# A change to a kernel

A Trainium2 kernel in Tile for eight cores. Each change is traced through the code before it is run; then its result is given, and at the end why.

## The inputs

From the reference program:

~~~python
D_MODEL = 2048
BATCH = 1
SEQ = 256
DEPTH = 2
GRID_W = 64
CTX_LEN = 256
D_MIX = D_MODEL
D_CONV = D_MIX // 4
D_LRU = D_MIX // 4
HEAD_DIM = 128
N_Q_HEADS = (D_MIX // 2) // HEAD_DIM
N_KV_HEADS = 2
GQA_GROUP = N_Q_HEADS // N_KV_HEADS
D_ATTN = N_Q_HEADS * HEAD_DIM
D_KV = N_KV_HEADS * HEAD_DIM
CONV_WIDTH = 31
LRU_CONV_WIDTH = 4
LRU_BLOCKS = 8
LRU_BLOCK = D_LRU // LRU_BLOCKS
LRU_C = 8.0
WINDOW = 128
Q_BLOCK = 128
ROPE_BASE = 10000.0
EPS = 1e-6
OFF_LRU_X = 0
OFF_K = OFF_LRU_X + D_LRU
OFF_V = OFF_K + D_KV
OFF_MEM_END = OFF_V + D_KV
OFF_CONV_GLU = OFF_MEM_END
OFF_CONV_GATE = OFF_CONV_GLU + 2 * D_CONV
OFF_LRU_GATE = OFF_CONV_GATE + D_CONV
OFF_Q = OFF_LRU_GATE + D_LRU
OFF_ATTN_GATE = OFF_Q + D_ATTN
D_IN = OFF_ATTN_GATE + D_ATTN
kernel_name = "hybrid_conv_rglru_swa_prefix_dit"
_drawn_inputs = setup_float32
def setup_float32(seed: int = 0) -> dict:
    key = jax.random.key(0)
    ks = jax.random.split(key, 24)
    f32 = jnp.float32
    def nrm(k, shape, s):
        return jax.random.normal(k, shape, f32) * s
    a0 = jax.random.uniform(ks[20], (DEPTH, 2, D_LRU), f32, 0.9, 0.999)
    return {
        "x": nrm(ks[0], (BATCH, SEQ, D_MODEL), 1.0),
        "c": nrm(ks[1], (BATCH, D_MODEL), 1.0),
        "ctx": nrm(ks[2], (BATCH, CTX_LEN, D_MODEL), 1.0),
        "c_ctx": nrm(ks[3], (D_MODEL,), 1.0),
        "norm_g": 1.0 + nrm(ks[4], (DEPTH, D_MODEL), 0.02),
        "w_ada": nrm(ks[5], (DEPTH, D_MODEL, 3 * D_MODEL), 0.5 * D_MODEL ** -0.5),
        "b_ada": nrm(ks[6], (DEPTH, 3 * D_MODEL), 0.02),
        "w_in": nrm(ks[7], (DEPTH, D_MODEL, D_IN), D_MODEL ** -0.5),
        "dw_w": nrm(ks[8], (DEPTH, CONV_WIDTH, D_CONV), CONV_WIDTH ** -0.5),
        "dw_b": nrm(ks[9], (DEPTH, D_CONV), 0.02),
        "ln_g": 1.0 + nrm(ks[10], (DEPTH, D_CONV), 0.02),
        "ln_b": nrm(ks[11], (DEPTH, D_CONV), 0.02),
        "pw_w": nrm(ks[12], (DEPTH, D_CONV, D_CONV), D_CONV ** -0.5),
        "pw_b": nrm(ks[13], (DEPTH, D_CONV), 0.02),
        "lru_conv_w": nrm(ks[14], (DEPTH, 2, LRU_CONV_WIDTH, D_LRU), LRU_CONV_WIDTH ** -0.5),
        "lru_conv_b": nrm(ks[15], (DEPTH, 2, D_LRU), 0.02),
        "lru_w_r": nrm(ks[16], (DEPTH, 2, LRU_BLOCKS, LRU_BLOCK, LRU_BLOCK), LRU_BLOCK ** -0.5),
        "lru_b_r": nrm(ks[17], (DEPTH, 2, D_LRU), 0.02),
        "lru_w_i": nrm(ks[18], (DEPTH, 2, LRU_BLOCKS, LRU_BLOCK, LRU_BLOCK), LRU_BLOCK ** -0.5),
        "lru_b_i": nrm(ks[19], (DEPTH, 2, D_LRU), 0.02),
        "lru_lam": jnp.log(a0) - jnp.log1p(-a0),
        "attn_sink": nrm(ks[21], (DEPTH, N_Q_HEADS), 1.0),
        "w_out": nrm(ks[22], (DEPTH, D_MIX, D_MODEL), D_MIX ** -0.5),
        "final_g": 1.0 + nrm(ks[23], (D_MODEL,), 0.02),
    }
def setup_float32(seed=0):
    import zlib
    import numpy as np
    out = dict(_drawn_inputs(seed))
    spreads = {}
    factors = {'ctx': 2.679,
     'norm_g': 8.0,
     'b_ada': 3.052,
     'dw_b': 8.0,
     'ln_g': 8.0,
     'ln_b': 8.0,
     'pw_b': 8.0,
     'lru_conv_b': 5.924,
     'lru_b_r': 8.0,
     'lru_b_i': 8.0,
     'attn_sink': 8.0,
     'final_g': 2.881}
    for name, (base, spread) in spreads.items():
        noise = np.random.default_rng([zlib.crc32(name.encode()), seed]).standard_normal(out[name].shape)
        drawn = base * np.exp(spread * noise) if base else spread * noise
        out[name] = __import__('jax').numpy.asarray(drawn.astype(out[name].dtype))
    for name, factor in factors.items():
        out[name] = (out[name] * factor).astype(out[name].dtype)
    return out
def setup_inputs():
    return {k: jnp.asarray(v).astype(jnp.bfloat16) for k, v in setup_float32(0).items()}
~~~

## The kernel

This version passes the check below. Parts that the changes do not touch are left out, as marked.

~~~python
import numpy as np
import ml_dtypes
from concourse import mybir
import concourse.bass as bass
ACT = mybir.ActivationFunctionType
ALU = mybir.AluOpType
BF = mybir.dt.bfloat16
F32 = mybir.dt.float32
F16 = mybir.dt.float16
MESH = ("core_a", "core_b", "hbm")
GROUPS = [list(range(8))]
SCALE = 128.0 ** -0.5
EPS = 1e-6
OFF_K, OFF_V, OFF_A, OFF_B = 512, 768, 1024, 1536
OFF_CG, OFF_LG, OFF_Q, OFF_AG = 2048, 2560, 3072, 4096
def input_shard_spec():
    return {
        "x": (None, None, MESH), "ctx": (None, None, MESH), "norm_g": (None, MESH),
        "w_out": (None, None, MESH), "dw_w": (None, None, MESH), "dw_b": (None, MESH),
        "lru_conv_w": (None, None, None, MESH), "lru_conv_b": (None, None, MESH),
        "lru_w_r": (None, None, MESH, None, None), "lru_b_r": (None, None, MESH),
        "lru_w_i": (None, None, MESH, None, None), "lru_b_i": (None, None, MESH),
        "lru_lam": (None, None, MESH), "attn_sink": (None, MESH), "final_g": (MESH,),
    }
C_ID, C_I2, C_IU, C_DUP, C_SUM, C_MASK, C_END = 0, 128, 256, 320, 448, 576, 1088
F_ID, F_ROT, F_COSK, F_SINK, F_COSQ, F_SINQ, F_END = 0, 128, 256, 512, 768, 1024, 1280
def make_consts():
    c = np.zeros((128, C_END), np.float32)
    f = np.zeros((128, F_END), np.float32)
    p = np.arange(128)
    c[p, C_ID + p] = 1
    f[p, F_ID + p] = 1
    for m in range(128):
        if (m % 64) < 32:
            f[m + 32, F_ROT + m] = -1
        else:
            f[m - 32, F_ROT + m] = 1
    c[p, C_I2 + p % 64] = 1
    for i in range(64):
        c[64 + i, C_IU + i] = 1
        c[i, C_DUP + i] = 1
        c[i, C_DUP + 64 + i] = 1
        c[i, C_SUM + 64 + i] = 0.5
        c[64 + i, C_SUM + 64 + i] = 0.5
    keys = np.arange(256)
    for b in range(2):
        q = b * 128 + p
        c[:, C_MASK + 256 * b: C_MASK + 256 * b + 256] = np.where(
            np.abs(keys[None, :] - q[:, None]) <= 128, 0.0, -1e30)
    t = np.arange(256)
    row, col = (t // 64).astype(np.float32), (t % 64).astype(np.float32)
    inv = (10000.0 ** (-np.arange(0, 64, 2, dtype=np.float32) / 64)).astype(np.float32)
    ar, ac = row[:, None] * inv, col[:, None] * inv
    ang = np.concatenate([ar, ar, ac, ac], -1)
    cos, sin = np.cos(ang), np.sin(ang)
    sgn = np.where((p % 64) < 32, -1.0, 1.0)
    for k in range(2):
        f[:, F_COSK + 128 * k: F_COSK + 128 * k + 128] = cos[128 * k: 128 * k + 128]
        f[:, F_SINK + 128 * k: F_SINK + 128 * k + 128] = sin[128 * k: 128 * k + 128] * sgn[None, :]
    f[:, F_COSQ: F_COSQ + 256] = cos.T
    f[:, F_SINQ: F_SINQ + 256] = sin.T
    return c.astype(ml_dtypes.bfloat16), f
# ... lines 63 to 66 left out
        self.plan, self.d, self.n, self.slot = plan, d, shape[1], None
# ... lines 68 to 75 left out
        self.bank, self.proto, self.chain = bank, ap, chain
# ... lines 77 to 80 left out
    def rearrange(self, *a, **k):
        return self._do("rearrange", a, k)
    def bitcast(self, *a, **k):
        return self._do("bitcast", a, k)
# ... lines 85 to 93 left out
        self.__dict__.update(plan=plan, name=name, real=real)
# ... lines 95 to 98 left out
def _size(d):
    return {BF: 2, F16: 2}.get(d, 4)
# ... lines 101 to 105 left out
        bank = None
# ... lines 107 to 139 left out
        for kk in ("out", "accum_out"):
# ... lines 141 to 177 left out
    def cost(self, method, a, k, outs, reads, eng=None):
# ... lines 179 to 184 left out
        if method in ("matmul", "transpose"):
# ... lines 186 to 190 left out
        if method in ("activation", "copy"):
# ... lines 192 to 201 left out
        if not f and method in ("tensor_copy", "tensor_scalar"):
# ... lines 203 to 313 left out
LOOK = 0.15
def kernel(tc, ins, outs):
    nc = tc.nc
    out = outs[0]
    plan = Plan()
    V, S, G, PE, SY = (Engine(plan, n, e) for n, e in (("DVE", nc.vector), ("ACT", nc.scalar), ("Pool", nc.gpsimd), ("PE", nc.tensor), ("SP", nc.sync)))
# ... lines 320 to 324 left out
    ET = mybir.EngineType
    MANUAL = {ET.Pool, ET.SP, ET.Activation, ET.PE, ET.DVE}
    with tc.sbuf_pool(name="keep", bufs=1) as kp, tc.sbuf_pool(name="work", bufs=2) as wp, \
            tc.psum_pool(name="ps", bufs=1) as pp:
        def K(name, shape, d=BF):
            return kp.tile(shape, d, name=name)
        rings = {}
        def W(tag, shape, d=F16, bufs=1):
            ring = rings.setdefault(tag, [])
            turn = rings.setdefault((tag, "n"), [0])
            turn[0] += 1
            if len(ring) < bufs:
                ring.append(wp.tile(shape, d, name=f"{tag}_{len(ring)}", tag=f"{tag}_{len(ring)}", bufs=1))
            return ring[(turn[0] - 1) % bufs]
        plan.banks = [pp.tile([128, 512], F32, name=f"bank{i}", tag=f"bank{i}", bufs=1) for i in range(8)]
        def PS(tag, shape, d=F32, bufs=2):
            return Bank(plan, shape, d)
        hall = [K(f"hall{h}", [128, 8, 2, 256], F16) for h in range(2)]
        kvg = [K(f"kvg{h}", [128, 2, 8, 48], F32) for h in range(2)]
        yr = [K(f"yr{l}", [128, 8, 32], F16) for l in range(2)]
        sgr = [K("sgr0", [64, 8, 64], F16), K("sgr1", [64, 8, 32], F16)]
# ... lines 346 to 349 left out
        ssqf = [K(f"ssqf{t}", [128, 8, 1], F32) for t in range(2)]
        shg = [K(f"shg{l}", [128, 8, 4], F16) for l in range(2)]
        shared = [t[:] for t in hall + kvg + yr + sgr + zaall + [zcl] + [ssq0g] + ssqg + ssqf + shg]
        with tc.collective(replica_groups=GROUPS, shared_outs=shared, sems=40) as cc:
            sem_i = [0]
            def bcast(dst, src, pat, whole=None, a2a=False):
                s = cc.sems[sem_i[0]]
                sem_i[0] += 1
                kw = {"rearrange": pat} if a2a else {"repeat": pat}
                def go():
                    inc = cc.remote_dma_broadcast_einops(dst, src, remote_sem=s, **kw)
                    cc.wait_inc(s, inc, acquire=[dst if whole is None else whole])
                n, d = plan.shape(dst)
                plan.push("Pool", [(None, go, (), {})], [src], [dst], 0.4, 1.2, int(dst.shape[0]) * n * _size(d) / 360e3)
            with tc.manual_schedule(engines=MANUAL):
# ... lines 365 to 383 left out
                pida = nc.scalar.partition_id()
                def late(dst, src):
                    G.dma_start(out=dst, in_=src)
                def early(dst, src, t):
                    nc.scalar.dma_start(out=dst, in_=src)
                    plan.push("ACT", [], [], [dst], 0.0, t, 0)
# ... lines 390 to 397 left out
                early(rawB[93:123, :], taps[64:64 + 30 * 128].rearrange("(m c) -> m c", c=128), 11.5)
                early(rawB[92:93, 64:128], taps[0:64].rearrange("(m c) -> m c", c=64), 12.0)
                early(rawB[123:124, 0:64], taps[61 * 64:62 * 64].rearrange("(m c) -> m c", c=64), 12.5)
                for i in range(2):
                    early(rawB[72:74, 64 * i: 64 * i + 64], ins["dw_b"][:, :], 13.0)
                early(consts[:, 128:C_MASK], ctab[:, 128:C_MASK], 14.0)
                for i, nm in enumerate(("lru_conv_b", "lru_b_r", "lru_b_i", "lru_lam")):
                    early(rawB[16 + 2 * i: 18 + 2 * i, :], ins[nm].rearrange("l d c -> l (d c)"), 15.0 + 0.5 * i)
                early(rawB[56:72, 64:128], ins["lru_conv_w"].rearrange("l d k c -> (l d k) c"), 17.0)
                late(rawB[0:8, :], ins["ln_g"].rearrange("l (k p) -> (l k) p", p=128))
                late(rawB[8:16, :], ins["ln_b"].rearrange("l (k p) -> (l k) p", p=128))
                late(rawB[76:92, 0:64], ins["pw_b"].rearrange("l (r c) -> (l r) c", c=64))
                gwraw = K("gwraw", [128, 2, 2, 64])
                for i, nm in enumerate(("lru_w_r", "lru_w_i")):
                    late(gwraw[:, :, i], ins[nm][:, :, 0].rearrange("l d i j -> (d i) l j"))
                w_ada = [[None] * 3, [None] * 3]
                win = [[None] * 5, [None] * 5]
                wout = [None, None]
                pwf = [None, None]
                def load_ada(l, j):
                    t = w_ada[l][j]
                    if t is None:
                        t = W("ada", [128, 16, 256], BF, 3)
                    src = ins["w_ada"][l].rearrange("(p k) f -> p k f", p=128)
                    for q in range(2):
                        SY.dma_start(out=t[:, 8 * q: 8 * q + 8], in_=src[:, 8 * q: 8 * q + 8, bass.ds(pid * 256 + 2048 * j, 256)])
                    w_ada[l][j] = t
                COLS = (((0, OFF_B, 64), (64, OFF_K, 32), (96, OFF_V, 32)), ((0, OFF_A, 64), (64, OFF_LG, 64)),
                        ((0, OFF_CG, 64), (64, 0, 64)), ((0, OFF_Q, 128),), ((0, OFF_AG, 128),))
                def new_win(l, j):
                    win[l][j] = W(f"win{j}", [128, 16, 128], BF, 1)
                def load_win(l, j):
                    if win[l][j] is None:
                        new_win(l, j)
                    src = ins["w_in"][l].rearrange("(k p) f -> p k f", p=128)
                    for dst, off, n in COLS[j]:
                        for q in range(n // 64 or 1):
                            w = 16 // (n // 64 or 1)
                            SY.dma_start(out=win[l][j][:, w * q: w * q + w, dst: dst + n], in_=src[:, w * q: w * q + w, bass.ds(pid * n + off, n)])
                def load_wout(l):
                    t = W("wout", [128, 16, 256], BF, 2)
                    wout[l] = t
                    w = ins["w_out"][l]
                    SY.dma_start(out=t[0:64, 8:16], in_=w[0:512].rearrange("(k p) f -> p k f", p=64))
                    SY.dma_start(out=t[64:128, 8:16], in_=w[512:1024].rearrange("(k p) f -> p k f", p=64))
                    for q in range(2):
                        SY.dma_start(out=t[:, 4 * q: 4 * q + 4], in_=w[1024 + 512 * q: 1536 + 512 * q].rearrange("(k p) f -> p k f", p=128))
                def load_pw(l):
                    pwf[l] = W("pwf", [128, 4, 512], BF, 2)
                    SY.dma_start(out=pwf[l][:], in_=ins["pw_w"][l].rearrange("(k p) f -> p k f", p=128))
                identb = consts[:, C_ID: C_ID + 128]
                identf = cf[:, 0:128]
                load_ada(0, 1)
                w_ada[0][0] = W("ada", [128, 16, 256], BF, 3)
                mhalf = K("mhalf", [128, 4], F32)
                V.memset(mhalf[:], -0.5)
                ssq0 = K("ssq0", [128, 4], F32)
                sqj = K("sqj", [128, 256])
                for t in range(4):
                    V.scalar_tensor_tensor(out=sqj[:], in0=xin[:, t], scalar=1.0, in1=xin[:, t], op0=ALU.mult, op1=ALU.mult, accum_out=ssq0[:, t:t + 1])
                bcast(ssq0g[:], ssq0[:], "R p t -> S p R t")
                V.tensor_copy(w_ada[0][0][:, 0, 0:1], ssq0[:, 3:4])
                load_ada(0, 0)
# ... lines 461 to 472 left out
                ident = K("ident", [128, 128], F16)
                V.tensor_copy(ident[:], identb)
                ident = ident[:]
                def rstd16(allt, n):
                    tot = W("tot", [128, 4], F32, 2)
                    V.tensor_reduce(out=tot[:, 0:n], in_=allt[:].rearrange("p r t -> p t r"), axis=mybir.AxisListType.X, op=ALU.add)
                    V.tensor_scalar(out=tot[:, 0:n], in0=tot[:, 0:n], scalar1=1.0 / 2048 / 256, scalar2=EPS / 256, op0=ALU.mult, op1=ALU.add)
                    r = W("rstd", [128, 4], F32, 2)
                    G.tensor_tensor(out=r[:, 0:n], in0=tot[:, 0:n], in1=mhalf[:, 0:n], op=ALU.pow)
                    return r
                r0 = rstd16(ssq0g, 4)
                parC = K("parC", [128, 2, 8], F32)
                trp = PS("tr", [128, 1024], BF)
                for t in range(2):
                    PE.transpose(trp[:, 8 * t: 8 * t + 8], rawC[:, 128 * t: 128 * t + 128], identb[0:8, 0:8])
                V.tensor_copy(parC[:].rearrange("p t n -> p (t n)"), trp[:, 0:16])
                b1 = K("b1", [128, 2, 2], F32)
# ... lines 490 to 517 left out
                def gate_rows():
# ... lines 519 to 521 left out
                    S.copy(gbc[:], gp[:])
                def rstd_bc(l, r, n, lo):
                    rp = PS("mm", [128, 512])
                    for t in range(n):
                        PE.matmul(rp[:, 128 * t: 128 * t + 128], r[:, t:t + 1].broadcast_to([128, 128]), identf, start=True, stop=True)
                    S.copy(rbc[l][:, lo: lo + 128 * n], rp[:, 0:128 * n])
# ... lines 528 to 546 left out
                hl = hls[1]
                def warm(n, x):
                    for i in range(n):
                        wps = PS("S", [128, 512])
                        PE.matmul(wps[:, 0:x.shape[-1]], identb if x.dtype == BF else ident, x, start=True, stop=True)
# ... lines 552 to 560 left out
                SY.dma_start(out=sinkb[:], in_=ins["attn_sink"].rearrange("l o -> o l").broadcast_to([128, 2]))
                load_pw(0)
                fgr = K("fgr", [128, 256])
                SY.dma_start(out=fgr[:], in_=ins["final_g"].rearrange("(o f) -> o f", o=1).broadcast_to([128, 256]))
                w_ada[0][2] = W("ada", [128, 16, 256], BF, 3)
                bh = K("bh", [128, 4], F32)
                dwh = K("dwh", [128, 2, 17, 2])
                pwbh = K("pwbh", [128, 16], F32)
                lcw = K("lcw", [128, 16])
                gw = K("gw", [128, 2, 2, 128])
                sinkc = K("sinkc", [128, 2], F32)
                nsink = K("nsink", [128, 2], F32)
# ... lines 573 to 580 left out
                def prep_params():
# ... lines 582 to 587 left out
                    V.tensor_copy(parB[:], trp[:, 0:124])
                    V.tensor_scalar(out=bh[:], in0=parB[:, 18:22], scalar1=0.5, scalar2=None, op0=ALU.mult)
                    V.memset(dwh[:], 0.0)
                    for l, steps, e, c0 in ((0, 0, 0, 92), (0, 1, 1, 24), (1, 0, 0, 39), (1, 1, 1, 108)):
                        V.tensor_scalar(out=dwh[:, l, steps: steps + 16, e], in0=parB[:, c0: c0 + 16], scalar1=0.5, scalar2=None, op0=ALU.mult)
                    V.memset(dwh[64:128, 0, 16:17, 1], 0.0)
                    V.memset(dwh[0:64, 1, 0:1, 0], 0.0)
                    V.tensor_scalar(out=pwbh[:], in0=parB[:, 76:92], scalar1=0.5, scalar2=None, op0=ALU.mult)
                    V.tensor_copy(lcw[:], parB[:, 56:72])
                def prep_lru():
                    for d in range(2):
                        V.tensor_copy(gw[64 * d: 64 * d + 64, :, :, 64 * d: 64 * d + 64], gwraw[64 * d: 64 * d + 64])
                    V.tensor_scalar(out=spt[:, 0:2], in0=parB[:, 22:24], scalar1=-1.0, scalar2=0.0, op0=ALU.mult, op1=ALU.max)
                    V.scalar_tensor_tensor(out=spt[:, 2:4], in0=parB[:, 22:24], scalar=-1.0, in1=parB[:, 22:24], op0=ALU.mult, op1=ALU.min)
                    S.activation(spt[:, 2:4], spt[:, 2:4], ACT.Exp)
                    S.activation(spt[:, 2:4], spt[:, 2:4], ACT.Ln, bias=1.0)
                    V.tensor_tensor(out=spt[:, 0:2], in0=spt[:, 0:2], in1=spt[:, 2:4], op=ALU.add)
                    V.tensor_scalar(out=sp4[:], in0=spt[:, 0:2], scalar1=4.0, scalar2=None, op0=ALU.mult)
                    V.tensor_scalar(out=sp4n[:], in0=spt[:, 0:2], scalar1=-4.0, scalar2=None, op0=ALU.mult)
                def prep_sink():
                    V.tensor_copy(sinkc[:], sinkb[:])
                    V.tensor_scalar(out=nsink[:], in0=sinkb[:], scalar1=-1.0, scalar2=None, op0=ALU.mult)
                def build_dw(l):
                    dwd[l] = W("dwd", [128, 17, 128], BF, 1)
                    for m0, m1 in ((0, 4), (4, 8), (8, 12), (12, 17)):
                        dims = [128, 2 * (m1 - m0), 64]
                        G.tensor_tensor(out=dwd[l][:, m0:m1].rearrange("p m (e c) -> p (m e) c", e=2),
                                        in0=consts[:, C_I2: C_I2 + 64].rearrange("p (o j) -> p o j", o=1).broadcast_to(dims),
                                        in1=dwh[:, l, m0:m1].rearrange("p m (e o) -> p (m e) o", o=1).broadcast_to(dims), op=ALU.mult)
                def build_lc(l):
                    lcd[l] = W("lcd", [128, 7, 2, 64], BF, 1)
                    G.memset(lcd[l][:], 0.0)
                    iu = consts[:, C_IU: C_IU + 64].rearrange("p (o j) -> p o j", o=1).broadcast_to([128, 4, 64])
                    for d in range(2):
                        dst = lcd[l][:, 0:4, 0] if d == 0 else lcd[l][:, 3:7, 1][:, ::-1]
                        wv = lcw[:, 8 * l + 4 * d: 8 * l + 4 * d + 4].rearrange("p (m o) -> p m o", o=1).broadcast_to([128, 4, 64])
                        G.tensor_tensor(out=dst, in0=iu, in1=wv, op=ALU.mult)
                hs = [K(f"hs{l}", [128, 512], F16) for l in range(2)]
                KT = [K(f"KT{l}", [128, 512], F32) for l in range(2)]
                VS = [K(f"VS{l}", [128, 4, 128], F16) for l in range(2)]
                cv = [K(f"cv{l}", [128, 5, 2], F32) for l in range(2)]
                def cols(hv):
                    return 256 * hv[0], 256 * hv[-1] + 256
                def in_proj(l, j, hv, ip=None):
                    if ip is None:
                        ip = {}
                    for h in hv:
                        ip[h] = PS("ip", [128, 256])
                        for k in range(16):
                            PE.matmul(ip[h][:], win[l][j][:, k], hall[h][:, k // 2, k % 2, :], start=(k == 0), stop=(k == 15))
                    return ip
                def shift_proj(l, j):
                    cp = PS("mm", [128, 2])
                    for k in range(16):
                        PE.matmul(cp[:], win[l][j][:, k], shg[l][:, k // 2, 2 * (k % 2): 2 * (k % 2) + 2], start=(k == 0), stop=(k == 15))
                    V.tensor_copy(cv[l][:, j], cp[:])
                def evac(l, j, ip, hv, dst, d=F16, dve=False):
                    for h in hv:
                        src = ip[h][:]
                        if l == 1:
                            t = W("ev" + ("f" if d == F32 else "h"), [128, 256], d)
                            V.tensor_tensor(out=t[:], in0=src, in1=rbc[l][:, 256 * h: 256 * h + 256], op=ALU.mult)
                            V.tensor_scalar(out=dst(h), in0=t[:], scalar1=cv[l][:, j, h:h + 1], scalar2=None, op0=ALU.add)
                        elif dve:
                            V.tensor_copy(dst(h), src)
                        else:
                            S.copy(dst(h), src)
                def into(u):
                    return lambda h: u[:, 256 * h: 256 * h + 256]
                LO, UP, ALL = slice(0, 64), slice(64, 128), slice(0, 128)
                def tile_b(l, hv, ip, thA=None, u=None, dve=True):
                    if u is None:
                        u = W("uB", [128, 512], F32)
                    evac(l, 0, ip, hv, into(u), F32, dve)
                    if thA is not None:
                        lo, hi = cols(hv)
                        S.activation(thA[LO, lo:hi], u[LO, lo:hi], ACT.Tanh, scale=0.5)
                    return u
                def kv_send(l, hv, u):
                    for h in hv:
                        tp = PS("tr", [128, 256], F32)
                        for b in range(2):
                            PE.transpose(tp[:, 128 * b: 128 * b + 128], u[:, 256 * h + 128 * b: 256 * h + 128 * b + 128], identf)
                        tv = tp[:].rearrange("p (t c) -> p t c", t=2)
                        kvl = W("kvl", [128, 2, 48], F32, 2)
                        V.tensor_copy(kvl[:, :, 0:32], tv[:, :, 64:96])
                        V.tensor_copy(kvl[:, :, 32:48].bitcast(F16), tv[:, :, 96:128])
                        bcast(kvg[h][:], kvl[:], "R p t c -> S p t R c")
                def kv_recv(l, h):
                    kv = kvg[h]
                    kc = W("kc", [128, 2, 128], F32, 2)
                    V.tensor_copy(kc[:].rearrange("p t (r c) -> p t r c", r=4), kv[:, :, bass.ds(kv4, 4), 0:32])
                    if h == 1:
                        kx = W("kx", [128, 2, 128], F32)
                        cosk = cf[:, F_COSK: F_COSK + 256].rearrange("p (t c) -> p t c", t=2)
                        sink_ = cf[:, F_SINK: F_SINK + 256].rearrange("p (t g a c) -> p (t g) a c", t=2, g=2, a=2)
                        V.tensor_tensor(out=kx[:].rearrange("p t (g a c) -> p (t g) a c", g=2, a=2),
                                        in0=kc[:].rearrange("p t (g a c) -> p (t g) a c", g=2, a=2)[:, :, ::-1], in1=sink_, op=ALU.mult)
                        V.tensor_tensor(out=kc[:], in0=kc[:], in1=cosk, op=ALU.mult)
                        V.tensor_tensor(out=kc[:], in0=kc[:], in1=kx[:], op=ALU.add)
                    tp = PS("tr", [128, 512], F32)
                    for t in range(2):
                        PE.transpose(tp[:, 128 * t: 128 * t + 128], kc[:, t], identf)
                    S.copy(KT[l][:, 256 * h: 256 * h + 256], tp[:, 0:256])
                    V.tensor_copy(VS[l][:, 2 * h: 2 * h + 2].rearrange("p t (r c) -> p t r c", r=4), kv[:].bitcast(F16)[:, :, bass.ds(kv4, 4), 64:96])
                def tile_a(l, hv, ip, thA):
                    lo, hi = cols(hv)
                    u = W("uA", [128, 512])
                    evac(l, 1, ip, hv, into(u), F16, True)
                    yg = W("yg", [128, 512])
                    for h in hv:
                        c = slice(256 * h, 256 * h + 256)
                        S.activation(thA[UP, c], u[UP, c], ACT.Tanh, scale=0.5)
                        V.scalar_tensor_tensor(out=yg[:, c], in0=thA[:, c], scalar=1.0, in1=u[:, c], op0=ALU.add, op1=ALU.mult)
                    return yg
                def tile_c(l, hv, ip):
                    evac(l, 2, ip, hv, lambda h: xl[:, h, 3:259])
                def tile_c_gate(l, hv):
                    lo, hi = cols(hv)
                    h0, h1 = hv[0], hv[-1] + 1
                    u = xl[LO, h0:h1, 3:259]
                    th = W("thC", [128, 2, 256])
                    S.activation(th[LO, h0:h1], u, ACT.Tanh, scale=0.5)
                    sg = W("sg", [128, 2, 256])
                    V.scalar_tensor_tensor(out=sg[LO, h0:h1], in0=th[LO, h0:h1], scalar=1.0, in1=u, op0=ALU.add, op1=ALU.mult)
                    bcast(sgr[l][:], sg[LO, h0:h1].rearrange("p h f -> p (h f)"), "R p (S f) -> S p R f", a2a=True)
                def conv_dup(l, hv, yg):
                    for h in hv:
                        dp = PS("mm", [128, 256])
                        PE.matmul(dp[:], consts[:, C_DUP: C_DUP + 128], yg[:, 256 * h: 256 * h + 256], start=True, stop=True)
                        V.tensor_copy(ydup[LO, h, 16:272], dp[LO])
                        S.copy(ydup[UP, h, 15:271], dp[UP])
                def conv_mm(l, hv):
                    n = 128 * len(hv)
                    cp = PS("mm", [128, 256])
                    for m in range(17):
                        PE.matmul(cp[:, 0:n], dwd[l][:, m], ydup[:, hv[0]: hv[-1] + 1, 2 * m: 2 * m + 256: 2], start=(m == 0), stop=(m == 16))
                    yc = W("yc", [128, 256])
                    S.activation(yc[:, 0:n], cp[:, 0:n], ACT.Identity, bias=parB[:, 72 + l: 73 + l])
                    bcast(yr[l][:, :, 0: n // 8], yc[:, 0:n], "R p (S f) -> S p R f", a2a=True)
                    return yc
# ... lines 729 to 781 left out
                def halves(hv):
                    return [(h, slice(256 * h, 256 * h + 256)) for h in hv]
                def lru_conv(l, hv):
                    xc = W("xc", [128, 512])
                    for h, c in halves(hv):
                        xp = PS("mm", [128, 256])
                        for s in range(7):
                            PE.matmul(xp[:], lcd[l][:, s].rearrange("p d c -> p (d c)"), xl[:, h, s: s + 256], start=(s == 0), stop=(s == 6))
                        V.tensor_scalar(out=xc[:, c], in0=xp[:], scalar1=parB[:, 16 + l: 17 + l], scalar2=None, op0=ALU.add)
                    return xc
                def lru_gates(l, hv, xc):
                    th = [W(f"thg{i}", [128, 512], F32) for i in range(2)]
                    for h, c in halves(hv):
                        for i in range(2):
                            gp = PS("S", [128, 256])
                            PE.matmul(gp[:], gw[:, l, i], xc[:, c], start=True, stop=True)
                            S.activation(th[i][:, c], gp[:], ACT.Tanh, bias=bh[:, 2 * i + l: 2 * i + l + 1], scale=0.5)
                    return th
                def lru_decay(l, hv, xc, th):
                    thr, thi = th
                    a = W("a", [128, 512], F32)
                    t2 = W("t2", [128, 512], F32)
                    v = W("v", [128, 512], F32)
                    for h, c in halves(hv):
                        S.activation(a[:, c], thr[:, c], ACT.Exp, bias=sp4n[:, l:l + 1], scale=sp4n[:, l:l + 1])
                        S.activation(t2[:, c], thr[:, c], ACT.Tanh, bias=sp4[:, l:l + 1], scale=sp4[:, l:l + 1])
                        S.activation(v[:, c], a[:, c], ACT.Square)
                        V.scalar_tensor_tensor(out=thi[:, c], in0=thi[:, c], scalar=1.0, in1=xc[:, c], op0=ALU.add, op1=ALU.mult)
                        V.scalar_tensor_tensor(out=v[:, c], in0=v[:, c], scalar=1.0, in1=t2[:, c], op0=ALU.add, op1=ALU.mult)
                    return a, v, thi
                def lru_scan(l, hv, a, v, thi):
                    H = hs[l]
                    for h, c in halves(hv):
                        V.scalar_tensor_tensor(out=v[:, c], in0=v[:, c], scalar=0.5, in1=thi[:, c], op0=ALU.mult, op1=ALU.mult)
                        V.tensor_tensor_scan(out=H[LO, c], data0=a[LO, c], data1=v[LO, c], initial=0.0 if h == 0 else H[LO, 255:256], op0=ALU.mult, op1=ALU.add)
                        V.tensor_tensor_scan(out=H[UP, c][:, ::-1], data0=a[UP, c][:, ::-1], data1=v[UP, c][:, ::-1],
                                             initial=0.0 if h == 0 else H[UP, 0:1], op0=ALU.mult, op1=ALU.add)
                def lru_out(l, hv, yg):
                    lo, hi = cols(hv)
                    zl = W("zl", [128, 512])
                    for h, c in halves(hv):
                        yp = PS("mm", [128, 256])
                        PE.matmul(yp[:], consts[:, C_SUM: C_SUM + 128], hs[l][:, c], start=True, stop=True)
                        V.tensor_tensor(out=zl[UP, c], in0=yp[UP], in1=yg[UP, c], op=ALU.mult)
                    bcast(zcl[UP, :, lo:hi], zl[UP, lo:hi], "R p f -> S p R f")
                    return zl
                def tile_q(l, hv, ip):
                    u = W("uQ", [128, 512], F32)
                    evac(l, 3, ip, hv, into(u), F32)
                    return u
                def rope_q(u):
# ... lines 833 to 840 left out
                    return q1
                def tile_ag(l, hv, ip):
                    lo, hi = cols(hv)
                    u = W("uG", [128, 512])
# ... lines 845 to 899 left out
                def out_proj0(h):
                    hl = W("hloc", [128, 2, 256], F16, 2)
                    sq = W("sq", [128, 2, 256], F32)
                    for f in range(2):
                        op = PS("ip", [128, 256])
                        for i in range(16):
                            k = i
                            plan.split = i == 8
                            PE.matmul(op[:], wout[0][:, k, 128 * f: 128 * f + 128], zk(h, k), start=(i == 0), stop=(i == 15))
                        V.scalar_tensor_tensor(out=x1T[h][:, f], in0=op[:], scalar=gcol[0][:, f, h:h + 1], in1=xT[h][:, f], op0=ALU.mult, op1=ALU.add)
                        V.tensor_scalar(out=hl[:, f], in0=x1T[h][:, f], scalar1=gs[1][:, f, h:h + 1], scalar2=None, op0=ALU.mult)
                        S.activation(sq[:, f], x1T[h][:, f], ACT.Square)
                    bcast(hall[h][:], hl[:], "R p t f -> S p R t f")
                    return sq, hl
                def next_stats(h, sq):
                    sp = PS("mm", [128, 2])
                    for t in range(2):
                        for f in range(2):
                            PE.matmul(sp[:, t:t + 1], sq[:, f, 128 * t: 128 * t + 128], ones[:], start=(f == 0), stop=(f == 1))
                    sl = W("ssql", [128, 2], F32)
                    S.copy(sl[:], sp[:])
                    bcast(ssqg[h][:], sl[:], "R p t -> S p R t")
                x1 = K("x1", [128, 2, 256], F32)
                def residual1():
                    tp = PS("tr", [128, 512])
                    for t in range(2):
                        for f in range(2):
                            PE.transpose(tp[:, 256 * t + 128 * f: 256 * t + 128 * f + 128], x1T[1][:, f, 128 * t: 128 * t + 128], identf)
                    S.copy(x1[:].rearrange("p t f -> p (t f)"), tp[:])
                def out_proj1(t, x_new):
                    op = PS("ip", [128, 256])
# ... lines 931 to 946 left out
                tile_b(0, L1, ipB, thA, u, False)
                ipA = in_proj(0, 1, C1)
                kv_send(0, B2, u)
                in_proj(0, 1, L1, ipA)
                build_lc(0)
                yg = tile_a(0, B2, ipA, thA)
                ipQ = in_proj(0, 3, C1)
                conv_dup(0, B2, yg)
                in_proj(0, 3, L1, ipQ)
                prep_sink()
                qu = tile_q(0, B2, ipQ)
                yc = conv_mm(0, B2)
                S.copy(w_ada[0][2][LO, 0, 0:1], yc[LO, 0:1])
                load_ada(0, 2)
                load_wout(0)
                load_ada(1, 1)
# ... lines 963 to 1013 left out
                ada_shift(1, ada_mv(1, 0))
                next_stats(1, sq)
                build_lc(1)
                build_dw(1)
                sq, hl = out_proj0(0)
                new_win(1, 3)
                V.tensor_copy(win[1][3][:, 0, 0:1], hl[:, 0, 0:1])
                for j in (3, 4):
                    load_win(1, j)
                load_pw(1)
                load_wout(1)
                load_ada(1, 2)
                for j in (0, 1, 2, 3, 4):
                    shift_proj(1, j)
                next_stats(0, sq)
                if True:
                    thA = W("thA", [128, 512])
                    ipB = in_proj(1, 0, L1)
                    rstd_bc(1, rstd16(ssqg[1], 2), 2, 256)
                    u = tile_b(1, L1, ipB, thA)
                    ipA = in_proj(1, 1, L1)
                    kv_send(1, L1, u)
                    yg = tile_a(1, L1, ipA, thA)
                    ipC = in_proj(1, 2, L1)
                    conv_dup(1, L1, yg)
                    rstd_bc(1, rstd16(ssqg[0], 2), 2, 0)
                    in_proj(1, 2, C1, ipC)
                    yc = conv_mm(1, L1)
                    tile_c(1, B2, ipC)
                    ipB = in_proj(1, 0, C1)
                    tile_c_gate(1, L1)
                    xc = lru_conv(1, B2)
                    u = tile_b(1, C1, ipB)
                    ipQ = in_proj(1, 3, L1)
                    th = lru_gates(1, B2, xc)
                    kv_send(1, C1, u)
                    kv_recv(1, 1)
                    dec = lru_decay(1, B2, xc, th)
                    qu = tile_q(1, L1, ipQ)
                    ipG = in_proj(1, 4, L1)
                    S.activation(dec[1][:], dec[1][:], ACT.Sqrt)
                    q1 = rope_q(qu)
                    tq, mv, rs = conv_norm(1, L1)
# ... lines 1057 to 1080 left out
                    for t in range(2):
                        out_proj1(t, x2)
                        S.activation(sqj[:], x2[:, t], ACT.Square, accum_out=ssf[:, t:t + 1])
                        bcast(ssqf[t][:], ssf[:, t:t + 1], "R p t -> S p R t")
                        xg = W("xg", [128, 256], F16, 2)
                        V.tensor_tensor(out=xg[:], in0=x2[:, t], in1=fgb[:], op=ALU.mult)
                        bcast(xf[:, 8 * t: 8 * t + 8], xg[:], "R p f -> S p R f")
                    for t in range(2):
                        rf = rstd16(ssqf[t], 1)
                        for f in range(2):
                            o = W("o", [128, 1024], BF, 2)
                            src = xf[:, 8 * t + 4 * f: 8 * t + 4 * f + 4].rearrange("p r f -> p (r f)")
                            V.tensor_scalar(out=o[:], in0=src, scalar1=rf[:, 0:1], scalar2=None, op0=ALU.mult)
                            SY.dma_start(out=out[0, 128 * t: 128 * t + 128, 1024 * f: 1024 * f + 1024], in_=o[:])
                plan.run()
~~~

## The check

Each version is built for the chip and then run in the instruction-level simulator with its race detector on. The run must end, and the outputs must be finite and agree with the reference within bounds. A version can fail by a data race, a semaphore race, a deadlock, NaN or inf, wrong values, a read of memory that it has not written, or a refusal by the build. The simulator fills memory that was never written with NaN and refuses most reads of bytes that still belong to an earlier tile. Tile gives a tile its slot at its first write; tiles of one tag take their slots in the order in which the code first writes them, while other ready work may be reordered; a deadlock over slots is found when the kernel is built. The race detector takes semaphore waits and drains, with what follows from them, as order. Queue order serves between TensorE's matmuls and transposes, except in the row-tile case below; on another engine it does not order a compute instruction's write after an earlier compute instruction's read, whatever the distance. It also counts as data races, when nothing orders them, two engines on one PSUM bank and 32-partition quadrant, reads included; two matmuls from different row tiles of one tiling mode into one bank and quadrant; and two Pool instructions in which different Q7 cores both read or both write the same 16 partitions, the cores being counted from each operand's start partition. A wait on an engine's compute instruction covers its earlier compute instructions. Most reads of SBUF or PSUM bytes last written under another tensor's name are refused, padding included.

## Change 1, to the kernel above

~~~diff
--- before.py
+++ after.py
@@ -403,7 +403,8 @@
                 early(consts[:, 128:C_MASK], ctab[:, 128:C_MASK], 14.0)
                 for i, nm in enumerate(("lru_conv_b", "lru_b_r", "lru_b_i", "lru_lam")):
                     early(rawB[16 + 2 * i: 18 + 2 * i, :], ins[nm].rearrange("l d c -> l (d c)"), 15.0 + 0.5 * i)
-                early(rawB[56:72, 64:128], ins["lru_conv_w"].rearrange("l d k c -> (l d k) c"), 17.0)
+                for d in range(2):
+                    early(rawB[56 + 8 * d: 64 + 8 * d, 64 * d: 64 * d + 64], ins["lru_conv_w"][:, d], 17.0)
                 late(rawB[0:8, :], ins["ln_g"].rearrange("l (k p) -> (l k) p", p=128))
                 late(rawB[8:16, :], ins["ln_b"].rearrange("l (k p) -> (l k) p", p=128))
                 late(rawB[76:92, 0:64], ins["pw_b"].rearrange("l (r c) -> (l r) c", c=64))
@@ -443,12 +444,15 @@
                     for q in range(2):
                         SY.dma_start(out=t[:, 4 * q: 4 * q + 4], in_=w[1024 + 512 * q: 1536 + 512 * q].rearrange("(k p) f -> p k f", p=128))
                 def load_pw(l):
-                    pwf[l] = W("pwf", [128, 4, 512], BF, 2)
+                    if pwf[l] is None:
+                        pwf[l] = W("pwf", [128, 4, 512], BF, 2)
                     SY.dma_start(out=pwf[l][:], in_=ins["pw_w"][l].rearrange("(k p) f -> p k f", p=128))
                 identb = consts[:, C_ID: C_ID + 128]
                 identf = cf[:, 0:128]
                 load_ada(0, 1)
                 w_ada[0][0] = W("ada", [128, 16, 256], BF, 3)
+                epsc = K("epsc", [128, 1], F32)
+                V.memset(epsc[:], EPS / 256)
                 mhalf = K("mhalf", [128, 4], F32)
                 V.memset(mhalf[:], -0.5)
                 ssq0 = K("ssq0", [128, 4], F32)
@@ -478,7 +482,8 @@
                     V.tensor_reduce(out=tot[:, 0:n], in_=allt[:].rearrange("p r t -> p t r"), axis=mybir.AxisListType.X, op=ALU.add)
                     V.tensor_scalar(out=tot[:, 0:n], in0=tot[:, 0:n], scalar1=1.0 / 2048 / 256, scalar2=EPS / 256, op0=ALU.mult, op1=ALU.add)
                     r = W("rstd", [128, 4], F32, 2)
-                    G.tensor_tensor(out=r[:, 0:n], in0=tot[:, 0:n], in1=mhalf[:, 0:n], op=ALU.pow)
+                    for i in range(0, n, 2):
+                        G.tensor_tensor(out=r[:, i:min(n, i + 2)], in0=tot[:, i:min(n, i + 2)], in1=mhalf[:, 0:min(n, 2)], op=ALU.pow)
                     return r
                 r0 = rstd16(ssq0g, 4)
                 parC = K("parC", [128, 2, 8], F32)
@@ -566,7 +571,7 @@
                 bh = K("bh", [128, 4], F32)
                 dwh = K("dwh", [128, 2, 17, 2])
                 pwbh = K("pwbh", [128, 16], F32)
-                lcw = K("lcw", [128, 16])
+                lcw = K("lcw", [128, 8])
                 gw = K("gw", [128, 2, 2, 128])
                 sinkc = K("sinkc", [128, 2], F32)
                 nsink = K("nsink", [128, 2], F32)
@@ -593,7 +598,8 @@
                     V.memset(dwh[64:128, 0, 16:17, 1], 0.0)
                     V.memset(dwh[0:64, 1, 0:1, 0], 0.0)
                     V.tensor_scalar(out=pwbh[:], in0=parB[:, 76:92], scalar1=0.5, scalar2=None, op0=ALU.mult)
-                    V.tensor_copy(lcw[:], parB[:, 56:72])
+                    for d in range(2):
+                        V.tensor_copy(lcw[64 * d: 64 * d + 64], parB[64 * d: 64 * d + 64, 56 + 8 * d: 64 + 8 * d])
                 def prep_lru():
                     for d in range(2):
                         V.tensor_copy(gw[64 * d: 64 * d + 64, :, :, 64 * d: 64 * d + 64], gwraw[64 * d: 64 * d + 64])
@@ -615,13 +621,9 @@
                                         in0=consts[:, C_I2: C_I2 + 64].rearrange("p (o j) -> p o j", o=1).broadcast_to(dims),
                                         in1=dwh[:, l, m0:m1].rearrange("p m (e o) -> p (m e) o", o=1).broadcast_to(dims), op=ALU.mult)
                 def build_lc(l):
-                    lcd[l] = W("lcd", [128, 7, 2, 64], BF, 1)
-                    G.memset(lcd[l][:], 0.0)
-                    iu = consts[:, C_IU: C_IU + 64].rearrange("p (o j) -> p o j", o=1).broadcast_to([128, 4, 64])
-                    for d in range(2):
-                        dst = lcd[l][:, 0:4, 0] if d == 0 else lcd[l][:, 3:7, 1][:, ::-1]
-                        wv = lcw[:, 8 * l + 4 * d: 8 * l + 4 * d + 4].rearrange("p (m o) -> p m o", o=1).broadcast_to([128, 4, 64])
-                        G.tensor_tensor(out=dst, in0=iu, in1=wv, op=ALU.mult)
+                    lcd[l] = W("lcd", [128, 4, 128], BF, 1)
+                    G.tensor_tensor(out=lcd[l][:], in0=identb.rearrange("p (o j) -> p o j", o=1).broadcast_to([128, 4, 128]),
+                                    in1=lcw[:, 4 * l: 4 * l + 4].rearrange("p (m o) -> p m o", o=1).broadcast_to([128, 4, 128]), op=ALU.mult)
                 hs = [K(f"hs{l}", [128, 512], F16) for l in range(2)]
                 KT = [K(f"KT{l}", [128, 512], F32) for l in range(2)]
                 VS = [K(f"VS{l}", [128, 4, 128], F16) for l in range(2)]
@@ -673,6 +675,7 @@
                         V.tensor_copy(kvl[:, :, 0:32], tv[:, :, 64:96])
                         V.tensor_copy(kvl[:, :, 32:48].bitcast(F16), tv[:, :, 96:128])
                         bcast(kvg[h][:], kvl[:], "R p t c -> S p t R c")
+                    return kvl
                 def kv_recv(l, h):
                     kv = kvg[h]
                     kc = W("kc", [128, 2, 128], F32, 2)
@@ -690,6 +693,7 @@
                         PE.transpose(tp[:, 128 * t: 128 * t + 128], kc[:, t], identf)
                     S.copy(KT[l][:, 256 * h: 256 * h + 256], tp[:, 0:256])
                     V.tensor_copy(VS[l][:, 2 * h: 2 * h + 2].rearrange("p t (r c) -> p t r c", r=4), kv[:].bitcast(F16)[:, :, bass.ds(kv4, 4), 64:96])
+                cgT = K("cgT", [128, 512], F16)
                 def tile_a(l, hv, ip, thA):
                     lo, hi = cols(hv)
                     u = W("uA", [128, 512])
@@ -697,26 +701,34 @@
                     yg = W("yg", [128, 512])
                     for h in hv:
                         c = slice(256 * h, 256 * h + 256)
+                        V.scalar_tensor_tensor(out=ydup[LO, h, 16:272], in0=thA[LO, c], scalar=1.0, in1=u[LO, c], op0=ALU.add, op1=ALU.mult)
+                        S.copy(ydup[UP, h, 15:271], ydup[LO, h, 16:272])
                         S.activation(thA[UP, c], u[UP, c], ACT.Tanh, scale=0.5)
-                        V.scalar_tensor_tensor(out=yg[:, c], in0=thA[:, c], scalar=1.0, in1=u[:, c], op0=ALU.add, op1=ALU.mult)
+                        V.scalar_tensor_tensor(out=yg[UP, c], in0=thA[UP, c], scalar=1.0, in1=u[UP, c], op0=ALU.add, op1=ALU.mult)
                     return yg
                 def tile_c(l, hv, ip):
-                    evac(l, 2, ip, hv, lambda h: xl[:, h, 3:259])
+                    for h in hv:
+                        src = ip[h][:]
+                        c = slice(256 * h, 256 * h + 256)
+                        if l == 0:
+                            V.tensor_copy(xl[LO, h, 3:259], src[UP])
+                            S.copy(xl[UP, h, 3:259], src[UP][:, ::-1])
+                            S.copy(cgT[LO, c], src[LO])
+                        else:
+                            t = W("evh", [128, 256], F16)
+                            V.tensor_tensor(out=t[:], in0=src, in1=rbc[l][:, c], op=ALU.mult)
+                            V.tensor_scalar(out=xl[LO, h, 3:259], in0=t[UP], scalar1=cv[l][UP, 2, h:h + 1], scalar2=None, op0=ALU.add)
+                            S.activation(xl[UP, h, 3:259], t[UP][:, ::-1], ACT.Identity, bias=cv[l][UP, 2, h:h + 1])
+                            if h == 1:
+                                V.tensor_scalar(out=cgT[LO, c], in0=t[LO], scalar1=cv[l][LO, 2, h:h + 1], scalar2=None, op0=ALU.add)
                 def tile_c_gate(l, hv):
                     lo, hi = cols(hv)
-                    h0, h1 = hv[0], hv[-1] + 1
-                    u = xl[LO, h0:h1, 3:259]
-                    th = W("thC", [128, 2, 256])
-                    S.activation(th[LO, h0:h1], u, ACT.Tanh, scale=0.5)
-                    sg = W("sg", [128, 2, 256])
-                    V.scalar_tensor_tensor(out=sg[LO, h0:h1], in0=th[LO, h0:h1], scalar=1.0, in1=u, op0=ALU.add, op1=ALU.mult)
-                    bcast(sgr[l][:], sg[LO, h0:h1].rearrange("p h f -> p (h f)"), "R p (S f) -> S p R f", a2a=True)
-                def conv_dup(l, hv, yg):
-                    for h in hv:
-                        dp = PS("mm", [128, 256])
-                        PE.matmul(dp[:], consts[:, C_DUP: C_DUP + 128], yg[:, 256 * h: 256 * h + 256], start=True, stop=True)
-                        V.tensor_copy(ydup[LO, h, 16:272], dp[LO])
-                        S.copy(ydup[UP, h, 15:271], dp[UP])
+                    u = cgT[LO, lo:hi]
+                    th = W("thC", [128, 512])
+                    S.activation(th[LO, lo:hi], u, ACT.Tanh, scale=0.5)
+                    sg = W("sg", [128, 512])
+                    V.scalar_tensor_tensor(out=sg[LO, lo:hi], in0=th[LO, lo:hi], scalar=1.0, in1=u, op0=ALU.add, op1=ALU.mult)
+                    bcast(sgr[l][:], sg[LO, lo:hi], "R p (S f) -> S p R f", a2a=True)
                 def conv_mm(l, hv):
                     n = 128 * len(hv)
                     cp = PS("mm", [128, 256])
@@ -785,8 +797,8 @@
                     xc = W("xc", [128, 512])
                     for h, c in halves(hv):
                         xp = PS("mm", [128, 256])
-                        for s in range(7):
-                            PE.matmul(xp[:], lcd[l][:, s].rearrange("p d c -> p (d c)"), xl[:, h, s: s + 256], start=(s == 0), stop=(s == 6))
+                        for s in range(4):
+                            PE.matmul(xp[:], lcd[l][:, s], xl[:, h, s: s + 256], start=(s == 0), stop=(s == 3))
                         V.tensor_scalar(out=xc[:, c], in0=xp[:], scalar1=parB[:, 16 + l: 17 + l], scalar2=None, op0=ALU.add)
                     return xc
                 def lru_gates(l, hv, xc):
@@ -813,15 +825,14 @@
                     H = hs[l]
                     for h, c in halves(hv):
                         V.scalar_tensor_tensor(out=v[:, c], in0=v[:, c], scalar=0.5, in1=thi[:, c], op0=ALU.mult, op1=ALU.mult)
-                        V.tensor_tensor_scan(out=H[LO, c], data0=a[LO, c], data1=v[LO, c], initial=0.0 if h == 0 else H[LO, 255:256], op0=ALU.mult, op1=ALU.add)
-                        V.tensor_tensor_scan(out=H[UP, c][:, ::-1], data0=a[UP, c][:, ::-1], data1=v[UP, c][:, ::-1],
-                                             initial=0.0 if h == 0 else H[UP, 0:1], op0=ALU.mult, op1=ALU.add)
+                        V.tensor_tensor_scan(out=H[:, c], data0=a[:, c], data1=v[:, c], initial=0.0 if h == 0 else H[:, 255:256], op0=ALU.mult, op1=ALU.add)
                 def lru_out(l, hv, yg):
                     lo, hi = cols(hv)
                     zl = W("zl", [128, 512])
                     for h, c in halves(hv):
                         yp = PS("mm", [128, 256])
-                        PE.matmul(yp[:], consts[:, C_SUM: C_SUM + 128], hs[l][:, c], start=True, stop=True)
+                        PE.matmul(yp[:], consts[LO, C_SUM: C_SUM + 128], hs[l][LO, c], start=True, stop=False)
+                        PE.matmul(yp[:], consts[UP, C_SUM: C_SUM + 128], hs[l][UP, c][:, ::-1], start=False, stop=True)
                         V.tensor_tensor(out=zl[UP, c], in0=yp[UP], in1=yg[UP, c], op=ALU.mult)
                     bcast(zcl[UP, :, lo:hi], zl[UP, lo:hi], "R p f -> S p R f")
                     return zl
@@ -919,6 +930,7 @@
                     sl = W("ssql", [128, 2], F32)
                     S.copy(sl[:], sp[:])
                     bcast(ssqg[h][:], sl[:], "R p t -> S p R t")
+                    return sl
                 x1 = K("x1", [128, 2, 256], F32)
                 def residual1():
                     tp = PS("tr", [128, 512])
@@ -951,7 +963,6 @@
                 build_lc(0)
                 yg = tile_a(0, B2, ipA, thA)
                 ipQ = in_proj(0, 3, C1)
-                conv_dup(0, B2, yg)
                 in_proj(0, 3, L1, ipQ)
                 prep_sink()
                 qu = tile_q(0, B2, ipQ)
@@ -1017,15 +1028,14 @@
                 build_dw(1)
                 sq, hl = out_proj0(0)
                 new_win(1, 3)
-                V.tensor_copy(win[1][3][:, 0, 0:1], hl[:, 0, 0:1])
+                warm(8, hl[:].rearrange("p t f -> p (t f)"))
+                sl = next_stats(0, sq)
+                new_win(1, 3)
+                V.tensor_copy(win[1][3][:, 0, 0:1], sl[:, 0:1])
                 for j in (3, 4):
                     load_win(1, j)
-                load_pw(1)
-                load_wout(1)
-                load_ada(1, 2)
                 for j in (0, 1, 2, 3, 4):
                     shift_proj(1, j)
-                next_stats(0, sq)
                 if True:
                     thA = W("thA", [128, 512])
                     ipB = in_proj(1, 0, L1)
@@ -1035,7 +1045,6 @@
                     kv_send(1, L1, u)
                     yg = tile_a(1, L1, ipA, thA)
                     ipC = in_proj(1, 2, L1)
-                    conv_dup(1, L1, yg)
                     rstd_bc(1, rstd16(ssqg[0], 2), 2, 0)
                     in_proj(1, 2, C1, ipC)
                     yc = conv_mm(1, L1)
@@ -1046,7 +1055,12 @@
                     u = tile_b(1, C1, ipB)
                     ipQ = in_proj(1, 3, L1)
                     th = lru_gates(1, B2, xc)
-                    kv_send(1, C1, u)
+                    kvl = kv_send(1, C1, u)
+                    pwf[1] = W("pwf", [128, 4, 512], BF, 2)
+                    V.tensor_copy(pwf[1][:, 0, 0:1], kvl[:, 0, 0:1])
+                    load_pw(1)
+                    load_ada(1, 2)
+                    load_wout(1)
                     kv_recv(1, 1)
                     dec = lru_decay(1, B2, xc, th)
                     qu = tile_q(1, L1, ipQ)
@@ -1086,10 +1100,14 @@
                         V.tensor_tensor(out=xg[:], in0=x2[:, t], in1=fgb[:], op=ALU.mult)
                         bcast(xf[:, 8 * t: 8 * t + 8], xg[:], "R p f -> S p R f")
                     for t in range(2):
-                        rf = rstd16(ssqf[t], 1)
+                        tf = W("totf", [128, 1], F32, 2)
+                        V.tensor_reduce(out=tf[:], in_=ssqf[t][:].rearrange("p r t -> p t r"), axis=mybir.AxisListType.X, op=ALU.add)
+                        rf = W("rf", [128, 2], F32, 2)
+                        S.activation(rf[:, 1:2], tf[:], ACT.Sqrt, scale=1.0 / 2048 / 256, bias=epsc[:])
+                        V.reciprocal(out=rf[:, 0:1], in_=rf[:, 1:2])
                         for f in range(2):
                             o = W("o", [128, 1024], BF, 2)
                             src = xf[:, 8 * t + 4 * f: 8 * t + 4 * f + 4].rearrange("p r f -> p (r f)")
                             V.tensor_scalar(out=o[:], in0=src, scalar1=rf[:, 0:1], scalar2=None, op0=ALU.mult)
-                            SY.dma_start(out=out[0, 128 * t: 128 * t + 128, 1024 * f: 1024 * f + 1024], in_=o[:])
+                            (SY, S)[f].dma_start(out=out[0, 128 * t: 128 * t + 128, 1024 * f: 1024 * f + 1024], in_=o[:])
                 plan.run()
~~~

### Trace

1. Hunks in order.
 - `rawB[56:72, 64:128]`: one load becomes two, rows 56:64 with columns 0:64 and rows 64:72 with columns 64:128.
 - `load_pw`: allocates only if `pwf[l] is None`.
 - New `epsc` [128,1].
 - `rstd16`: the Pool power is taken two columns at a time.
 - `lcw` goes from 16 to 8 columns and is filled per half of the partitions.
 - `build_lc`: `lcd` goes from [128,7,2,64] to [128,4,128], a diagonal.
 - `kv_send` and `next_stats` return their tiles. New `cgT` [128,512].
 - `tile_a` writes `ydup` directly; `conv_dup` and its calls go.
 - `tile_c` fills `xl` LO forward and `xl` UP reversed, with the gate in `cgT`. `tile_c_gate` reads `cgT`.
 - `lru_conv`: 4 taps. `lru_scan`: one forward scan over 128 partitions. `lru_out`: two K=64 matmuls.
 - Layer 1 prefetch: `warm(8, ...)`, a second `new_win(1, 3)`, the marker taken from `sl`, and the loads of `pwf`, `ada` and `wout` moved later.
 - Tail: Sqrt and reciprocal replace the power; the second output DMA goes out on ACT.

2. Convolution weights. The source `ins["lru_conv_w"][:, d]` is [2,4,64] and the destination is [8,64], 512 elements each, in order l, k, c. Is a 3-D source against a 2-D destination accepted? The neighbouring loads use `rearrange` to match ranks, but here l has stride 512 and k has stride 64, so they cannot merge. The Trainium skill does not say whether the builder balances such a pair, so some risk of refusal stays. If accepted, row 56+8d+4l+k holds tap k, which `parB[64*d: 64*d+64, 56+8*d: 64+8*d]` turns into `lcw[:, 4l+k]`. For l=1, k=3, d=1 that is row 71 and `lcw` column 7, as `build_lc` reads it.

3. Unwritten bytes in `rawB`: rows 56:64 columns 64:128 and rows 64:72 columns 0:64 now get no load. Earlier, rows 56:72 columns 0:64 got none from the printed lines, and rows 76:92 still have none in columns 64:128. The initialising lines and part of `prep_params` are left out, so what fills the gaps is not visible. `lcw` itself copies only the loaded parts.

4. Do four causal taps match the earlier seven? The old backward direction had tap m at s = 6-m, giving the sum of w[m]·x[t+3-m]. The new UP half holds x reversed, so position τ = 255-t with tap m reads x_rev[τ+m-3], which is x[t+3-m]. For m=0 it is x[t+3], for m=3 it is x[t]; both agree. Columns read run from 0 to 258, inside the earlier range 0 to 261. `lcd[p,m,j]` = I[p,j]·`lcw[p,4l+m]`, so each partition keeps its own direction. The values hold.

5. Two engines on one bank in `tile_c`, l == 0. `V.tensor_copy(xl[LO, h, 3:259], src[UP])` and `S.copy(xl[UP, h, 3:259], src[UP][:, ::-1])` read the same bank and the same quadrants 2 and 3, which counts as a conflict even for two reads. The framework's bank tracker serialises any same-bank pair of two different engines within a tensor, so these get a semaphore. No conflict follows here. Moving 64 partitions from 64 to 0 has one input, so the two-input quadrant rule is not touched.

6. `tile_c`, l == 1: `t` is the one-buffer tag "evh", [128,256] F16, as `evac` uses it. `t[UP]` and `cv[l][UP, 2, h:h+1]` both start at partition 64. `cgT` is written for h=1 only; `tile_c_gate(1, L1)` reads columns 256:512, exactly those. In layer 0 `src[LO]` fills both halves. Written before read in each case.

7. `tile_a`: `ydup[LO, h, 16:272]` gets (thA+1)·u with both inputs at partition 0, then ACT copies it to UP at 15:271, the same shift as `conv_dup` had. `thA[LO]` comes from `tile_b`. For layer 1 only h=1 is written, and `conv_mm(1, L1)` reads h=1 only. `yg[LO]` is no longer written; the printed reader `lru_out` uses `yg[UP, c]`. Nothing is lost.

8. Scan: for h=0 the columns are 0:256 with initial 0.0; for h=1 they are 256:512 with `H[:, 255:256]`. In the reversed half, column 255 holds original position 0 of h=0, the state that the old `H[UP, 0:1]` carried. Values agree.

9. `lru_out`. The lines are
 `PE.matmul(yp[:], consts[LO, C_SUM: C_SUM + 128], hs[l][LO, c], start=True, stop=False)`
 `PE.matmul(yp[:], consts[UP, C_SUM: C_SUM + 128], hs[l][UP, c][:, ::-1], start=False, stop=True)`.
 Values: each adds 0.5·h into output rows 64:128, and the reversal restores position order, so the sum is right if the two run one after the other. Do they? The first has K=64 with operands at partition 0, the second K=64 with operands at partition 64. The TensorE page of the Trainium skill says that the row tile position must match where `lhsT` and `rhs` start in SBUF. These are therefore row tiles 0 and 64 of one 64-row tiling mode, with M=128. Both write `yp[:]`: one bank, 256 fp32 columns, all four quadrants.

10. Does something order the pair? They sit back to back on TensorE, and nothing printed puts a wait between them. The framework gives two TensorE instructions queue order only, and its bank safety explicitly leaves out row tiles writing one bank. The check accepts queue order between TensorE instructions except across row tiles. The PSUM page of the Trainium skill says that two TensorE writes from different row tiles of one tiling mode into one bank and quadrant collide: error 1004 at four or more fp32 columns, and here there are 256. The old line was one K=128 matmul with a single row tile. The unseen `link` and `run` could in principle add something, but no printed line does. `start=False` shows accumulation into the same bytes, so separate quadrants are no escape. It occurs for every half in layer 0 and again in layer 1.

11. Prefetch. `new_win(1, 3)` twice returns the same tile, since the ring "win3" has one buffer. `warm(8, ...)` takes x as [128,512] F16 with `ident` F16 into a full bank; K is 128, so no second row tile. `pwf[1]` is allocated and marked from `kvl`, then `load_pw(1)` reuses it. `load_ada(1, 2)` still follows `ada_mv(1, 0)`. No cycle shows, though the users of these tiles are partly left out.

12. Tail. `rstd16` is called with n = 4 and 2; pieces 0:2 and 2:4 cover n = 4, and both Pool pieces start at partition 0, so the same cores meet. Final norm: Sqrt(tot/2048/256 + EPS/256), then a reciprocal, equals the former power of -0.5. `epsc` is written by a memset long before. The ACT output DMA reads `o`, a tracked tile.

13. Weighing: the certain finding is the pair in `lru_out`, unordered on every schedule because only queue order separates the row tiles. The rank mismatch in the weight load would come earlier, at build, but is only possible. The forecast is a data race on the PSUM bank of `yp`, met first in layer 0.

Verdict before the run: it fails with a data race (chance of passing: 8 in 100).

### Result

The version failed with a data race.

~~~text
concourse.bass_interp.WorkerRaceCondition: Worker process crashed during simulation: 1 (exit code 1), 2 (exit code 1), 3 (exit code 1), 4 (exit code 1), 5 (exit code 1), 6 (exit code 1), 7 (exit code 1), 8 (exit code 1)
Worker 1 raised bass_rust.PsumBankConflict: PSUM bank conflict (core 0): PE WRITE(bank1_106) and the earlier PE WRITE(bank1_106) both use PSUM bank 1, partitions 0-31, and nothing orders them: the earlier instruction is PE instruction #917 and engine PE is only synchronized with PE instructions through #835. PSUM collision: two Tensor Engine matmuls from different row tiles (stationary operands at SBUF partitions 0 and 64, tiling mode 64x128) write the same PSUM bank quadrant (partitions 0-127 and 0-127) without ordering. The PE array runs different row tiles of one tiling mode concurrently; o [cut]
Prior Instruction I-1018 :  PE Matmult wait:S[DVE_88]>=126 out=[dt.float32@bank1_106_set:[[512, 128], [1, 256]]] in=[dt.float16@hs0_224_set:[[512, 64], [1, 256]], dt.bfloat16@consts_141_set+448:[[1088, 64], [1, 128]]] start_tensor_calc=True stop_tensor_calc=False tile_size=(64, 128) tile_position=(0, 0) ldweights=False  layer=timed_kernel
Current Instruction I-1019 :  PE Matmult out=[dt.float32@bank1_106_set:[[512, 128], [1, 256]]] in=[dt.float16@hs0_224_set+33023:[[512, 64], [-1, 256]], dt.bfloat16@consts_141_set+70080:[[1088, 64], [1, 128]]] start_tensor_calc=False stop_tensor_calc=True tile_size=(64, 128) tile_position=(64, 0) ldweights=False  update:S[PE_88]+=42 layer=timed_kernel
Prior Instruction Traceback:
File "kernel.py", line 1113, in kernel
plan.run()
File "kernel.py", line 305, in run
getattr(real, method)(*[fix(x) for x in a], **{kk: fix(x) for kk, x in k.items()})
~~~

## Trying a fix

Steps 9 and 10 found it. I-1018 and I-1019 are `lru_out`'s K=64 matmuls on `hs0`, at `tile_position` (0, 0) and (64, 0); both write `bank1_106`. #917 is the earlier; PE is synchronized only through #835. The message is cut. The repair needs one row tile.

~~~diff
--- before.py
+++ after.py
@@ -832,7 +832,7 @@
                     for h, c in halves(hv):
                         yp = PS("mm", [128, 256])
-                        PE.matmul(yp[:], consts[LO, C_SUM: C_SUM + 128], hs[l][LO, c], start=True, stop=False)
-                        PE.matmul(yp[:], consts[UP, C_SUM: C_SUM + 128], hs[l][UP, c][:, ::-1], start=False, stop=True)
-                        V.tensor_tensor(out=zl[UP, c], in0=yp[UP], in1=yg[UP, c], op=ALU.mult)
+                        PE.matmul(yp[:], consts[:, C_DUP: C_DUP + 128], hs[l][:, c], start=True, stop=False)
+                        PE.matmul(yp[:], identb, hs[l][:, c][:, ::-1], start=False, stop=True)
+                        V.scalar_tensor_tensor(out=zl[UP, c], in0=yp[UP], scalar=0.5, in1=yg[UP, c], op0=ALU.mult, op1=ALU.mult)
                     bcast(zcl[UP, :, lo:hi], zl[UP, lo:hi], "R p f -> S p R f")
                     return zl
~~~

Both matmuls now have K=128 from partition 0, so queue order serves. In rows 64:128 of `yp`, `C_DUP` gives the forward LO state and `identb` adds the reversed UP state; the scalar 0.5 restores the mean. Rows 0:64 are not read. No tile is added. The remaining risk is a later fault in layer 1, or wrong values from the padding of `xl`, whose filling is left out; a pass is more likely. Chance of passing: 83 in 100.

The patched version passed the check.

The run confirms that full-height operands close the fault, though the version was not run on a chip. It is a cure. "The repair needs one row tile" is too strong, since a wait between the matmuls, or separate banks with a later add, would also do. The forward scan stays. The printed lines show no second such pair.

## Why change 1 failed

Queue order serves between TensorE instructions except across row tiles: the check states this, and the PSUM page named in step 10 leaves the synchronization of row tiles to software. Before the change a single full-height matmul summed both directions, so there was no second tile to order. A run on a chip would be harmed: the same page reports error 1004 for such a pair at four or more fp32 columns per matmul.

The trace in hindsight. Steps 9 and 10 decided it, and they hold. The rank doubt of step 2 is settled for the build: the failing version was built and reached the simulator, and the patched version keeps that load. The gaps in `rawB` of step 3, `link` and `run` in step 10 and the unseen users in step 11 rested on left-out lines. The message shows that nothing ordered the pair, and the patched version, which leaves the load and prefetch lines alone, closes the rest for the check.

To carry over. When matmuls use only part of the partitions, accumulating or not, check where each stationary operand starts: two from different row tiles of one tiling mode that write one PSUM bank and quadrant need an order beyond TensorE queue order, such as a wait. Operands in one row tile, or outputs in separate banks or quadrants, remove the need.
